# A change to a kernel

A Trainium2 kernel in raw Bass. Each change is traced through the code before it is run; then its result is given, and at the end why.

## The inputs

From the reference program:

~~~python
D_MODEL = 1024
BATCH = 1
SEQ = 512
DEPTH = 2
DEC_BATCH = 1
DEC_SEQ = 32
PAST_LEN = 1024
CHUNK = 64
N_EVEN = (DEPTH + 1) // 2
N_ODD = DEPTH // 2
EPS = 1e-6
A_CHUNK = 128
A_WIDTH = D_MODEL // 2
A_HEADS = 4
A_GROUP = A_WIDTH // A_HEADS
B_HEAD_DIM = 64
B_Q_HEADS = (D_MODEL // 2) // B_HEAD_DIM
B_KV_HEADS = 2
B_GROUPS = B_Q_HEADS // B_KV_HEADS
B_WINDOW = 128
B_WIN_CHUNKS = B_WINDOW // CHUNK
B_QW = B_Q_HEADS * B_HEAD_DIM
B_KW = B_KV_HEADS * B_HEAD_DIM
ROPE_DIMS = B_HEAD_DIM // 4
ROPE_THETA = 500000.0
AB_IN = 2 * A_WIDTH + B_QW + 2 * B_KW
AB_OUT = A_WIDTH + B_QW
C_WINDOWS = (2, 4, 8, 16)
C_GROUPS = len(C_WINDOWS)
C_GROUP = D_MODEL // C_GROUPS
C_HIST = max(C_WINDOWS) - 1
D_FF = -(-8 * D_MODEL // (3 * 256)) * 256
kernel_name = 'hybrid_streaming_encoder_step'
_drawn_inputs = setup_inputs
def setup_inputs(seed: int = 0) -> dict:
    key = jax.random.key(seed)
    ks = jax.random.split(key, 18)
    f32 = jnp.float32
    nrm = lambda k, shape, s: jax.random.normal(k, shape, f32) * s
    return {
        'x_prompt': nrm(ks[0], (BATCH, SEQ, D_MODEL), 1.0),
        'x_sample': nrm(ks[1], (DEC_BATCH, DEC_SEQ, D_MODEL), 1.0),
        'cache_b_k': nrm(ks[2], (N_EVEN, DEC_BATCH, B_WINDOW, B_KV_HEADS, B_HEAD_DIM), 1.0),
        'cache_b_v': nrm(ks[3], (N_EVEN, DEC_BATCH, B_WINDOW, B_KV_HEADS, B_HEAD_DIM), 1.0),
        'state_c_pool': nrm(ks[4], (N_ODD, DEC_BATCH, C_HIST, D_MODEL), 1.0),
        'norm_g': 1.0 + nrm(ks[5], (DEPTH, 4, D_MODEL), 0.05),
        'ab_w_in': nrm(ks[6], (N_EVEN, D_MODEL, AB_IN), D_MODEL ** -0.5),
        'a_ln_g': 1.0 + nrm(ks[7], (N_EVEN, A_WIDTH), 0.05),
        'a_ln_b': nrm(ks[8], (N_EVEN, A_WIDTH), 0.02),
        'a_ws': nrm(ks[9], (N_EVEN, A_HEADS, A_CHUNK, A_CHUNK), A_CHUNK ** -0.5),
        'a_bs': 1.0 + nrm(ks[10], (N_EVEN, A_HEADS, A_CHUNK), 0.05),
        'b_sinks': nrm(ks[11], (N_EVEN, B_Q_HEADS), 0.5),
        'ab_w_out': nrm(ks[12], (N_EVEN, AB_OUT, D_MODEL), AB_OUT ** -0.5),
        'c_w': nrm(ks[13], (N_ODD, C_GROUPS, C_GROUP, C_GROUP), C_GROUP ** -0.5),
        'c_scale': 1.0 + nrm(ks[14], (N_ODD, D_MODEL), 0.05),
        'ffn_w_in': nrm(ks[15], (DEPTH, D_MODEL, 2 * D_FF), D_MODEL ** -0.5),
        'ffn_w_out': nrm(ks[16], (DEPTH, D_FF, D_MODEL), D_FF ** -0.5),
    }
def setup_inputs(seed=0):
    import zlib
    import numpy as np
    out = dict(_drawn_inputs(seed))
    spreads = {}
    factors = {'a_ln_b': 2.956, 'b_sinks': 8.0}
    for name, (base, spread) in spreads.items():
        noise = np.random.default_rng([zlib.crc32(name.encode()), seed]).standard_normal(out[name].shape)
        drawn = base * np.exp(spread * noise) if base else spread * noise
        out[name] = __import__('jax').numpy.asarray(drawn.astype(out[name].dtype))
    for name, factor in factors.items():
        out[name] = (out[name] * factor).astype(out[name].dtype)
    return out
~~~

## The kernel

This version passes the check below. Parts that the changes do not touch are left out, as marked.

~~~python
from contextlib import ExitStack
import concourse.bass as bass
import numpy as np
from concourse import mybir
F32 = mybir.dt.float32
F32R = mybir.dt.float32r
ACT = mybir.ActivationFunctionType
ALU = mybir.AluOpType
AX = mybir.AxisListType
P = 128
D = 1024
KC = D // P
SEQ, DEC, PAST = 512, 32, 1024
TOK = SEQ + DEC
# ... lines 15 to 17 left out
CHUNK = 64
NCH = SEQ // CHUNK
HD = 64
AW = 512
AH = 4
NQ, NKV = 8, 2
ROPE, THETA = 16, 500000.0
WIN = 128
HIST = 15
POOLS = (2, 4, 8, 16)
EPS = 1e-6
MASKED = -1e30
# ... lines 30 to 42 stand in the diff
U_FO = (U_FI[0] + 2 * FC, U_FI[1] + 2 * FC)
U_C = U_FO[0] + 4 * KC
U_END = U_FO[1] + 4 * KC
NRAW, NSPLIT = 2, 4
assert U_C + 4 == U_FI[1]
# ... lines 48 to 60 left out
def shape_constants():
    pos = np.concatenate([np.arange(SEQ), PAST + np.arange(DEC)]).astype(np.float32)
    inv = np.float32(THETA) ** (-np.arange(ROPE // 2, dtype=np.float32) * np.float32(2.0) / np.float32(ROPE))
    ang = (pos[:, None] * inv.astype(np.float32)[None, :]).astype(np.float32)
    cos, sin = np.ones((P, TOK), np.float32), np.zeros((P, TOK), np.float32)
    for p in range(P):
        d = p % HD
# ... lines 68 to 76 stand in the diff
    with ExitStack() as ctx:
        def sb(name, shape, dt=F32, scope=ctx):
            return scope.enter_context(nc.sbuf_tensor(name, shape, dt))
        def sem(name):
            return ctx.enter_context(nc.semaphore(name))
        ps = ctx.enter_context(nc.psum_tensor("ps", [P, 8 * 512], F32))
        def flat(b, c0, n, p=P):
            return ps[0:p, b * 512 + c0:b * 512 + c0 + n]
# ... lines 85 to 89 left out
        xhi = sb("xhi", [P, KC, TOK], F32R)
        with ExitStack() as used:
            xlo = sb("xlo", [P, KC, TOK], F32R, used)
# ... lines 93 to 97 left out
        r_pre = sb("r_pre", [P, TOK])
        acc_post = sb("acc_post", [P, TOK])
        acc_pre = sb("acc_pre", [P, TOK])
        tmp = sb("tmp", [P, 2, TOK])
        tmp2 = sb("tmp2", [P, 2, TOK])
        ident = sb("ident", [P, P])
        gains = sb("gains", [P, 72])
        ssq = sb("ssq", [P, NT])
        rms = sb("rms", [P, NT])
        rstd = sb("rstd", [P, NT])
# ... lines 108 to 110 left out
        def gain(layer, j, k):
            c = (layer * 4 + j) * KC + k
            return gains[:, c:c + 1]
        def scale_c(k):
            return gains[:, 64 + k:65 + k]
        with ExitStack() as ab:
# ... lines 117 to 148 left out
            ln_rstd = ab_sb("ln_rstd", [P, NT])
        with ExitStack() as first:
            x_tok = sb("x_tok", [P, NT, D], F32, first)
            gain_rows = sb("gain_rows", [72, P], F32, first)
            ws = sb("ws", [P, AH, P], F32, first)
            k_cache = sb("k_cache", [CHUNK, P], F32, first)
        with ExitStack() as ffn:
# ... lines 156 to 169 stand in the diff
        w_hi, w_lo, w_used = sem("w_hi"), sem("w_lo"), sem("w_used")
        x_loaded = [sem(f"x_loaded{i}") for i in range(NT)]
# ... lines 172 to 178 stand in the diff
        ws_turned, wm_ready, kc_turned, kc_ready = sem("ws_turned"), sem("wm_ready"), sem("kc_turned"), sem("kc_ready")
        sum_ready, rms_ready, rstd_ready = sem("sum_ready"), sem("rms_ready"), sem("rstd_ready")
# ... lines 181 to 187 stand in the diff
        rope_done, k_s_ready, k_turned, k_out_ready = sem("rope_done"), sem("k_s_ready"), sem("k_turned"), sem("k_out_ready")
        gate_done, gate_biased, sinks_ready = sem("gate_done"), sem("gate_biased"), sem("sinks_ready")
        scored, s_masked, topped, peaked = sem("scored"), sem("s_masked"), sem("topped"), sem("peaked")
        shifted, sink_shifted, exp_done, summed = sem("shifted"), sem("sink_shifted"), sem("exp_done"), sem("summed")
        den_ready, rden_ready, p_ready = sem("den_ready"), sem("rden_ready"), sem("p_ready")
        p_turned, p_t_ready, pv_done, att_hi, att_lo = sem("p_turned"), sem("p_t_ready"), sem("pv_done"), sem("att_hi"), sem("att_lo")
# ... lines 194 to 205 stand in the diff
            rows = ab_w_in[0].rearrange("(k p) n -> p k n", p=P)
            out_rows = ab_w_out[0]
            def raw_free(m):
# ... lines 209 to 212 left out
            for t, (t0, n) in enumerate(TILES):
                src = x_prompt[0, t0:t0 + n, :] if t0 < SEQ else x_sample[0]
                sp.dma_start(x_tok[0:n, t, :], src).then_inc(x_loaded[t], 16)
# ... lines 216 to 239 left out
            for d in range(KC):
                m = U_OUT + d
                raw_free(m)
                dst = tiles(m).rearrange("p (k n) -> p k n", k=KC)
                cols = slice(d * P, (d + 1) * P)
# ... lines 245 to 278 left out
            for t, (t0, n) in enumerate(TILES):
# ... lines 280 to 283 left out
                dst = y_p[0, t0:t0 + n, :] if t0 < SEQ else y_s[0]
# ... lines 285 to 287 left out
        def _(pe):
# ... lines 289 to 304 left out
            def spread(n):
                pe.wait_ge(rstd_ready, n + 1)
                for t, (t0, w) in enumerate(TILES):
                    if n == 0:
                        lhs, rhs = rstd[0:w, t:t + 1].broadcast_to([w, P]), ident[0:w, 0:w]
                    else:
                        lhs, rhs = rstd[:, t:t + 1].broadcast_to([P, P]), ident[:, P - w:P]
                    mm = pe.matmul(flat(6, P + t0, w), lhs, rhs, start=True, stop=True)
                mm.then_inc(rstd_spread, 1)
# ... lines 314 to 374 left out
            for a in range(AH):
                bank = 2 * (a % 2)
# ... lines 377 to 388 left out
            def scores(c):
                bank = 2 + 2 * (c % 2)
# ... lines 391 to 429 left out
            def weigh_values(c):
# ... lines 431 to 440 left out
                for g in range(NKV):
                    cols = slice(g * HD, (g + 1) * HD)
# ... lines 443 to 479 left out
            for j in range(4):
                pe.wait_ge(z_evacuated, j + 1)
                mixer_out(U_OUT + 4 + j, j, 0, False)
            def ffn_layer(layer, n_post):
                base = U_FI[layer]
                xb = 8 * (2 * layer + 1)
                for k in range(KC):
                    pe.wait_ge(x_lo, xb + k + 1)
                    for j in range(3):
                        if k == 0:
                            pe.wait_ge(w_lo, base + j + 1)
                        mm = both_halves(2 * j, base + j, k, xhi, xlo, k, k == 0, k == KC - 1)
                        if k == KC - 1:
                            mm.then_inc(w_used, 1)
                pe.wait_ge(pre_added, 8 * (n_post // 2 + 1))
# ... lines 495 to 501 stand in the diff
                with pe.Fori(1, FC // 2) as i:
                    for j in range(4):
                        pe.wait_ge(w_lo, i * 4 + (base + j + 1))
                        if j % 2 == 0:
                            pe.wait_ge(gu_scaled, i * 2 + (FC * layer + j // 2 - 1))
                        for k in range(KC):
                            mm = both_halves(2 * j, base + j, k, xhi, xlo, k, k == 0, k == KC - 1)
# ... lines 509 to 511 left out
                with pe.Fori(0, KC // 2) as i:
                    for d in range(2):
                        pe.wait_ge(z_evacuated, i * 2 + (8 * (2 * layer + 1) + d - 1))
# ... lines 515 to 522 left out
                sum_squares(n_post + 2, acc_post)
                spread(n_post + 2)
            pe.wait_ge(acc_added, 8)
# ... lines 526 to 544 stand in the diff
                s = m % NSPLIT
# ... lines 546 to 558 stand in the diff
                        w = slice(k * 2 * P + o * P, k * 2 * P + (o + 1) * P)
                        mm = product(flat(bank + b, 0, HALF), whi[:, s, w], wlo[:, s, w],
                                     xhi[:, 2 * g + k, c], xlo[:, 2 * g + k, c], k == 0, k == 1)
                if o:
# ... lines 563 to 568 stand in the diff
            ffn_layer(1, 5)
# ... lines 570 to 576 stand in the diff
                        mm.then_inc(y_turned, 1)
            pe.wait_ge(y_ready_act, 1)
            for k in range(KC):
                mm = pe.transpose(flat(0, k * P, P, DEC), h[:, k, SEQ:TOK], ident[:, :])
            mm.then_inc(y_turned, 1)
        @block.scalar
        def _(act):
            def hi_part(m, i=0, step=0):
# ... lines 585 to 592 left out
                act.activation(whi[:, m % NSPLIT, 0:n], raw[:, m % NRAW, 0:n], ACT.Copy).then_inc(w_hi, 1)
            def root(n):
                if n == 0:
                    act.wait_ge(x_squared, NT)
                    src = ssq[:, :]
                else:
                    act.wait_ge(sum_ready, n)
# ... lines 600 to 606 stand in the diff
            act.dma_start(ident[:, :], constants[:, 0:P]).then_inc(ident_loaded, 16)
            act.dma_start(gain_rows[0:64, :], norm_g.rearrange("l j (k p) -> (l j k) p", p=P)).then_inc(gains_loaded, 16)
            act.dma_start(gain_rows[64:72, :], c_scale[0].rearrange("(k p) -> k p", p=P)).then_inc(gains_loaded, 16)
# ... lines 610 to 612 left out
            act.dma_start(cossin[:, :, :], constants[:, P:P + 2 * TOK].rearrange("p (a n) -> p a n", a=2)).then_inc(rope_loaded, 16)
# ... lines 614 to 620 left out
            act.activation(gains[:, :], flat(7, 0, 72), ACT.Copy).then_inc(gains_ready, 1)
            act.wait_ge(gains_ready, 1)
            for k in range(KC):
# ... lines 624 to 626 left out
                act.activation(xhi[:, k, :], h[:, k, :], ACT.Copy, scale=gain(0, 0, k)).then_inc(x_hi, 1)
# ... lines 628 to 637 left out
            act.wait_ge(rstd_ready, 1)
# ... lines 639 to 672 left out
            def attended_hi(c):
                act.wait_ge(pv_done, c + 1)
                cols, src = attended(c)
                act.activation(yhi[:, 4:8, cols], src, ACT.Copy).then_inc(att_hi, 1)
# ... lines 677 to 696 left out
            for t in range(AH):
                act.wait_ge(ya_ready, t + 1)
                act.activation(yhi[:, t, :], gated[:, t, :], ACT.Copy).then_inc(ya_hi, 1)
            def evacuate_z(s, n, chunk, i, step, bank, used, scale=1.0):
# ... lines 701 to 705 left out
                elif 8 * s + n >= 2:
                    act.wait_ge(acc_added, 8 * s + n - 1)
                act.activation(halves(tmp2[:, n % 2, :]), pair(bank), ACT.Square, scale=scale).then_inc(z_evacuated, 1)
            for d in range(KC):
# ... lines 710 to 716 stand in the diff
                for k in range(KC):
                    act.wait_ge(h_added, 8 * s + k + 1)
                    if split is not None:
                        act.activation(xhi[:, k, :], h[:, k, :], ACT.Copy, scale=split(k)).then_inc(x_hi, 1)
                    if k == 0:
                        act.activation(acc_pre[:, :], h[:, k, :], ACT.Square).then_inc(h_squared, 1)
                    else:
# ... lines 724 to 731 stand in the diff
                warm(ACT.Silu)
                act.wait_ge(out_stored, 16 * MIXER_STORES[layer])
                base = U_FI[layer]
                def tiles_pair(i, following, i2, step2):
                    for f in range(2):
                        act.wait_ge(gu_scaled, i * 2 + (FC * layer + f + 1))
                        act.activation(tmp2[:, 0, :], tmp[:, 0, :], ACT.Silu).then_inc(silu_done, 1)
                        hi_part(following + 2 * f, i2, step2)
                        act.wait_ge(m_ready, i * 2 + (FC * layer + f + 1))
                        act.activation(mhi[:, bass.ds(i * 2 + f, 1), :].rearrange("p o n -> p (o n)"), tmp2[:, 1, :],
                                       ACT.Copy).then_inc(m_hi, 1)
# ... lines 743 to 761 left out
                def evacuate_z_loop(s, d, i, bank, used):
                    act.wait_ge(w_used, i * 8 + used)
                    act.activation(halves(z[:, bass.ds(i * 2 + d, 1), :].rearrange("p o n -> p (o n)")), pair(bank), ACT.Copy)
                    act.wait_ge(acc_added, i * 2 + (8 * s + d - 1))
                    act.activation(halves(tmp2[:, d, :]), pair(bank), ACT.Square).then_inc(z_evacuated, 1)
                with act.Fori(0, KC // 2 - 1) as i:
                    chunks_pair(i, False)
# ... lines 769 to 795 stand in the diff
                    act.wait_ge(w_used, U_C + j + 1)
                act.activation(halves(z_pool[:, c, :]), pair(bank), ACT.Copy, scale=scale_c(c))
                act.wait_ge(acc_added, 16 + e - 1)
# ... lines 799 to 804 stand in the diff
            root(7)
            keep_spread(7, r_post)
            for t, (t0, n) in enumerate(TILES):
                if t % 2 == 0:
                    act.wait_ge(y_turned, t + 1)
                    act.activation(y_tok[0:n, t, :], flat(0 if t == NT - 1 else 2 * t, 0, D, n), ACT.Copy)\
                        .then_inc(y_ready_act, 1)
        @block.vector
        def _(dve):
            def lo_part(m, i=0, step=0):
                dve.wait_ge(w_hi, i * step + (m + 1) if step else m + 1)
                s, n = m % NSPLIT, unit_columns(m)
                dve.tensor_tensor(wlo[:, s, 0:n], raw[:, m % NRAW, 0:n], whi[:, s, 0:n].bitcast(F32), ALU.subtract)\
                    .then_inc(w_lo, 1)
            def invert(n):
                dve.wait_ge(rms_ready, n + 1)
                dve.reciprocal(rstd[:, :], rms[:, :]).then_inc(rstd_ready, 1)
            dve.memset(wm_t[CHUNK:P, :, 0:CHUNK], 0.0)
            dve.memset(v_s[DEC:CHUNK, :], 0.0).then_inc(set_gaps, 1)
            for k in range(KC + 1):
                if k < KC:
                    dve.wait_ge(x_turned, k + 1)
                    dve.tensor_copy(h[:, k, :], flat(2 * (k % 4), 0, TOK)).then_inc(h_first, 1)
                if k >= 1:
                    dve.wait_ge(x_hi, k)
                    dve.scalar_tensor_tensor(xlo[:, k - 1, :], h[:, k - 1, :], gain(0, 0, k - 1),
                                             xhi[:, k - 1, :].bitcast(F32), ALU.mult, ALU.subtract).then_inc(x_lo, 1)
                if k in (2, 5):
                    lo_part(k // 3)
# ... lines 834 to 841 stand in the diff
            dve.tensor_copy(sink_p[CHUNK:P, :], sinks[CHUNK:P, 1:NQ:2])
            for a in range(4):
                op = dve.tensor_copy(sink_s[a * DEC:(a + 1) * DEC, :], sinks[a * DEC:(a + 1) * DEC, a:NQ:4])
            op.then_inc(sinks_ready, 1)
            for t, (t0, n) in enumerate(TILES):
# ... lines 847 to 854 left out
            dve.tensor_tensor(v_t[:, :, :], flat(5, 0, 512).rearrange("p (j n) -> p j n", j=4),
                              rstd[:, 0:4].unsqueeze(2).broadcast_to([P, 4, P]), ALU.mult).then_inc(v_evacuated, 1)
            dve.tensor_scalar(v_s[0:DEC, :], flat(4, 0, P, DEC), rstd[0:DEC, 4:5], None, ALU.mult).then_inc(v_evacuated, 1)
# ... lines 858 to 861 left out
            for t, (t0, n) in enumerate(TILES):
                dve.tensor_scalar(va[0:n, t, :], va[0:n, t, :], mean_var[0:n, t, 0:1], ln_rstd[0:n, t:t + 1],
                                  ALU.subtract, ALU.mult).then_inc(va_normed, 1)
# ... lines 865 to 867 left out
            def rope_parts(r):
# ... lines 869 to 871 left out
                elif r == 0:
                    dve.wait_ge(x_lo, KC)
                src = pair((6, 0, 2, 4, 6)[r])
                dve.stream_shuffle(halves(tmp[:, r % 2, :]), src, swap).then_inc(rope_swapped, 1)
                dve.tensor_tensor(halves(tmp2[:, r % 2, :]), src, halves(cossin[:, 0, :]), ALU.mult).then_inc(rope_cosined, 1)
            def rope_sum(r):
# ... lines 878 to 885 left out
                dst = q_r[:, 0:4 * SEQ].rearrange("p (c t q) -> p c t q", c=NCH, t=4)[:, :, t, :]
# ... lines 887 to 905 left out
            def bias_gate(a):
                dve.wait_ge(gate_done, a + 1)
                bank = 2 * (a % 2)
# ... lines 909 to 917 left out
            def shift(c):
# ... lines 919 to 922 left out
                dst = s_sb[:, b, 0:n * P].rearrange("p (c s) -> p c s", c=n)[:, :, 0:w]
                srcs = [flat(2 + 2 * (c % 2) + g, 0, npg * P).rearrange("p (c s) -> p c s", c=npg)[:, :, 0:w]
                        for g in range(NKV)]
                scale = SCALE
# ... lines 927 to 929 left out
                if c == NCH:
# ... lines 931 to 934 left out
                    srcs, scale = [dst[:, g:g + 1, :] for g in range(NKV)], 1.0
# ... lines 936 to 956 left out
            def attended_lo(c):
                n = DEC if c == NCH else CHUNK
                cols, src = slice(c * CHUNK, c * CHUNK + n), flat(7, 0, 4 * n).rearrange("p (t q) -> p t q", t=4)
                dve.wait_ge(att_hi, c + 1)
                dve.tensor_tensor(ylo[:, 4:8, cols], src, yhi[:, 4:8, cols].bitcast(F32), ALU.subtract).then_inc(att_lo, 1)
            def evacuate_u(t):
                dve.wait_ge(w_used, U_IN + 11 + t)
                dve.tensor_tensor(halves(u_raw[:, t, :]), pair(0), halves(r_pre[:, :]), ALU.mult).then_inc(u_evacuated, 1)
# ... lines 965 to 979 left out
            for t in range(AH):
                dve.wait_ge(ya_hi, t + 1)
                dve.tensor_tensor(ylo[:, t, :], gated[:, t, :], yhi[:, t, :].bitcast(F32), ALU.subtract).then_inc(ya_lo, 1)
            def add_squares(s, n, slot, i=0, step=0):
                if step:
                    dve.wait_ge(z_evacuated, i * step + (8 * s + n + 1))
                    dve.wait_ge(acc_added, i * step + (8 * s + n))
                else:
                    dve.wait_ge(z_evacuated, 8 * s + n + 1)
                    if 8 * s + n:
                        dve.wait_ge(acc_added, 8 * s + n)
                dve.tensor_tensor(acc_post[:, :], acc_post[:, :], tmp2[:, slot, :], ALU.add).then_inc(acc_added, 1)
            dve.wait_ge(acc_zeroed, 1)
            for d in range(KC):
                if d < KC - 1:
                    lo_part(U_OUT + 4 + d)
# ... lines 996 to 1002 stand in the diff
                                             ALU.mult, ALU.subtract).then_inc(x_lo, 1)
                for k in range(KC):
                    if 8 * s + k >= 2:
                        dve.wait_ge(h_added, 8 * s + k - 1)
                    dve.tensor_tensor(tmp[:, k % 2, :], (z_pool if s == 2 else z)[:, k, :], r_post[:, :], ALU.mult).then_inc(z_scaled, 1)
                    if k and split:
                        lo(k - 1)
                    dve.wait_ge(z_scaled, 8 * s + k + 1)
                    dve.scalar_tensor_tensor(h[:, k, :], tmp[:, k % 2, :], gain(layer, post, k), h[:, k, :],
                                             ALU.mult, ALU.add).then_inc(h_added, 1)
                    if k == 5 and late is not None:
                        lo_part(late)
                if split:
# ... lines 1016 to 1022 stand in the diff
                def tiles_pair(i, following, i2, step2, looped):
                    for f in range(2):
                        at = (lambda v: i * 2 + (fb + f + v))
                        gate, up = pair(4 * f), pair(4 * f + 2)
                        r = halves(r_pre[:, :])
# ... lines 1028 to 1030 left out
                        dve.tensor_tensor(halves(tmp[:, 1, :]), up, r, ALU.mult).then_inc(gu_scaled, 1)
                        lo_part(following + 2 * f, i2, step2)
                        dve.wait_ge(silu_done, at(1))
                        dve.tensor_tensor(tmp2[:, 1, :], tmp2[:, 0, :], tmp[:, 1, :], ALU.mult).then_inc(m_ready, 1)
# ... lines 1035 to 1051 left out
                for d in range(2):
                    for j in range(4):
                        m = base + 8 * (KC // 2 - 1) + 4 * d + j + 4
                        if m < U_END and not (d == 1 and j == 3):
                            lo_part(m)
                    add_squares(s, KC - 2 + d, d)
            residual(0, 0, 1, (8, lambda k: gain(0, 2, k)), U_OUT + 11)
# ... lines 1059 to 1117 stand in the diff
            for t in (1, 3):
                dve.wait_ge(y_turned, t + 1)
                dve.tensor_copy(y_tok[:, t, :], flat(2 * t, 0, D)).then_inc(y_ready_dve, 1)
        @block.gpsimd
        def _(pool):
# ... lines 1123 to 1128 left out
            pool.memset(mask_s[:, DEC:CHUNK], MASKED).then_inc(set_sample, 1)
# ... lines 1130 to 1132 left out
            for t, (t0, n) in enumerate(TILES):
                pool.wait_ge(va_normed, t + 1)
                pool.tensor_tensor(va[0:n, t, :], va[0:n, t, :], ln_gb[0:n, 0, :], ALU.mult).then_inc(va_scaled, 1)
            for t, (t0, n) in enumerate(TILES):
                pool.wait_ge(va_scaled, t + 1)
                pool.tensor_tensor(va[0:n, t, :], va[0:n, t, :], ln_gb[0:n, 1, :], ALU.add).then_inc(va_ready, 1)
            pool.wait_ge(va_ready, NT)
            pool.dma_start(av_s[0, 0].rearrange("t h c -> t (h c)"), va[0:DEC, NT - 1, :]).then_inc(out_stored, 16)
            pool.wait_ge(v_evacuated, 2)
            pool.dma_start(bv_p[0, 0].rearrange("t g d -> t (g d)"), v_t[:, 3, :]).then_inc(out_stored, 16)
            pool.dma_start(bv_s[0, 0].rearrange("t g d -> t (g d)"), v_s[0:DEC, :]).then_inc(out_stored, 16)
            pool.wait_ge(rope_scaled, 2)
            for r in range(5):
                pool.wait_ge(rope_swapped, r + 1)
                pool.tensor_tensor(tmp[:, r % 2, :], tmp[:, r % 2, :], cossin[:, 1, :], ALU.mult).then_inc(rope_sined, 1)
                if r == 1:
                    pool.wait_ge(rope_done, 1)
                    pool.tensor_copy(k_s[:, 0:DEC], k_r[:, SEQ:TOK]).then_inc(k_s_ready, 1)
            pool.wait_ge(k_out_ready, 1)
            pool.dma_start(bk_p[0, 0].rearrange("t g d -> t (g d)"), k_out[:, 0, :]).then_inc(out_stored, 16)
            pool.dma_start(bk_s[0, 0].rearrange("t g d -> t (g d)"), k_out[0:DEC, 1, :]).then_inc(out_stored, 16)
            for c in range(NCH + 1):
# ... lines 1155 to 1158 left out
                pool.tensor_tensor(p, p, rden[:, b, 0:n].unsqueeze(2).broadcast_to([P, n, w]), ALU.mult).then_inc(p_ready, 1)
            for t in range(AH):
                pool.wait_ge(u_gelu, t + 1)
                pool.wait_ge(gate_biased, t + 1)
                pool.tensor_tensor(gated[:, t, :], gated[:, t, :], u_raw[:, t, :], ALU.mult).then_inc(ya_ready, 1)
            def add_squares(s):
                pool.wait_ge(h_squared, 8 * s + 1)
                pool.sem_inc(pre_added, 1)
                for k in range(1, KC):
                    pool.wait_ge(h_squared, 8 * s + k + 1)
                    pool.wait_ge(pre_added, 8 * s + k)
                    pool.tensor_tensor(acc_pre[:, :], acc_pre[:, :], tmp2[:, k % 2, :], ALU.add).then_inc(pre_added, 1)
            def zero_sum(n):
                pool.wait_ge(sum_ready, n)
                pool.memset(acc_post[:, :], 0.0).then_inc(acc_zeroed, 1)
# ... lines 1174 to 1201 stand in the diff
_INS = ["x_prompt", "x_sample", "cache_b_k", "cache_b_v", "state_c_pool", "norm_g", "ab_w_in", "a_ln_g", "a_ln_b",
        "a_ws", "a_bs", "b_sinks", "ab_w_out", "c_w", "c_scale", "ffn_w_in", "ffn_w_out"]
_OUTS = [(1, SEQ, D), (1, DEC, D), (1, 1, WIN, NKV, HD), (1, 1, WIN, NKV, HD), (1, 1, HIST, D),
         (1, 1, DEC, NKV, HD), (1, 1, DEC, NKV, HD), (1, 1, HIST, D), (1, 1, DEC, AH, P)]
def kernel(**inputs):
# ... lines 1207 to 1213 left out
    for name, a in named:
        arrays[f"in_{name}_dram"] = a
        args.append(nc.dram_tensor(f"in_{name}_dram", a.shape, _mybir.dt.from_np(a.dtype), kind="ExternalInput").ap())
    for i, shape in enumerate(_OUTS):
        args.append(nc.dram_tensor(f"out_{i}_dram", shape, _mybir.dt.float32, kind="ExternalOutput").ap())
# ... lines 1219 to 1221 left out
~~~

## The check

Each version is built for the chip and then run in the instruction-level simulator with its race detector on. The run must end, and the outputs must be finite and agree with the reference within bounds. A version can fail by a data race, a semaphore race, a deadlock, NaN or inf, wrong values, a read of memory that it has not written, or a refusal by the build. The simulator fills memory that was never written with NaN and refuses most reads of bytes that still belong to an earlier tile.

## Change 1, to the kernel above

~~~diff
--- before.py
+++ after.py
@@ -30,13 +30,11 @@
 SCALE = HD ** -0.5
 TILES = [(t * P, P) for t in range(SEQ // P)] + [(SEQ, DEC)]
 NT = len(TILES)
-EXT = HIST + SEQ + HIST + DEC
-EXP, EXS = HIST, 2 * HIST + SEQ
+BAND = P + HIST
 PIECES = ((0, 6), (6, 12), (12, 17), (17, 22))
 MIXER_STORES = (5, 7)
 OUT_BANKS = (2, 4, 6, 0)
-GROUPS = (1, 0, 3, 2)
-POOL_ORDER = (4, 5, 2, 3, 0, 1, 6, 7)
+GROUPS = (0, 1, 2, 3)
 U_IN = 0
 U_OUT = U_IN + 14
 U_FI = (U_OUT + 8, U_OUT + 8 + 2 * FC + 4 * KC + 4)
@@ -68,9 +66,19 @@
         if d < ROPE:
             cos[p] = np.cos(ang[:, d % (ROPE // 2)])
             sin[p] = np.sin(ang[:, d % (ROPE // 2)]) * (-1.0 if d < ROPE // 2 else 1.0)
-    inverse = np.stack([1.0 / np.minimum(np.arange(16) + 1, w) for w in POOLS]).astype(np.float32)
-    return np.concatenate([np.eye(P, dtype=np.float32), cos, sin,
-                           np.broadcast_to(inverse.reshape(1, -1), (P, 64))], axis=1)
+    return np.concatenate([np.eye(P, dtype=np.float32), cos, sin, pooling_matrices()], axis=1)
+def pooling_matrices():
+    j, i = np.arange(P)[:, None], np.arange(BAND)[None, :]
+    first, later, sample, history = [], [], [], []
+    for w in POOLS:
+        inside = (j <= i) & (j > i - w)
+        first.append(inside / np.minimum(i + 1, w) - (i == j))
+        later.append(inside / w - (i == j))
+        own = np.zeros((P, DEC))
+        own[P - DEC:] = later[-1][:DEC, :DEC]
+        sample.append(own)
+        history.append((j < HIST) * (j - HIST > i[:, :HIST] - w) / w)
+    return np.concatenate(first + later + sample + history, axis=1).astype(np.float32)
 def build(nc, x_prompt, x_sample, cache_k, cache_v, state, norm_g, ab_w_in, ln_g, ln_b, a_ws, a_bs, b_sinks,
           ab_w_out, c_w, c_scale, ffn_w_in, ffn_w_out, constants,
           y_p, y_s, bk_p, bv_p, cp_p, bk_s, bv_s, cp_s, av_s):
@@ -156,14 +164,16 @@
             mhi = sb("mhi", [P, FC, TOK], F32R, ffn)
             mlo = sb("mlo", [P, FC, TOK], F32R, ffn)
         with ExitStack() as pool_scope:
-            ext = sb("ext", [P, KC, EXT], F32, pool_scope)
-            win = [[sb(f"win{a}{b}", [P, 2, EXT], F32, pool_scope) for b in range(2)] for a in range(2)]
-            dif = sb("dif", [P, 2, 2, TOK], F32, pool_scope)
+            h_tok = sb("h_tok", [P, NT, D], F32, pool_scope)
             z_pool = sb("z_pool", [P, KC, TOK], F32, pool_scope)
             hist = sb("hist", [HIST, D], F32, pool_scope)
-            pool_out = sb("pool_out", [HIST, 2, D], F32, pool_scope)
-            early = sb("early", [P, 2, 16], F32, pool_scope)
-            inverse = sb("inverse", [P, 4, 16], F32, pool_scope)
+            pool_out = sb("pool_out", [P, 2, D], F32, pool_scope)
+            gain_diag = sb("gain_diag", [P, KC, P], F32, pool_scope)
+            band = sb("band", [P, 2, 4, BAND], F32, pool_scope)
+            band_s = sb("band_s", [P, 4, DEC], F32, pool_scope)
+            band_h = sb("band_h", [P, 4, HIST], F32, pool_scope)
+            band_r = sb("band_r", [P, NT - 1, 4, BAND], F32, pool_scope)
+            band_s_r = sb("band_s_r", [P, 4, DEC], F32, pool_scope)
         with ExitStack() as end:
             y_tok = sb("y_tok", [P, NT, D], F32, end)
         w_loaded = [sem(f"w_loaded{i}") for i in range(NRAW)]
@@ -172,7 +182,7 @@
         ident_loaded, gains_loaded, rope_loaded = sem("ident_loaded"), sem("gains_loaded"), sem("rope_loaded")
         ws_loaded, bs_loaded, ln_loaded = sem("ws_loaded"), sem("bs_loaded"), sem("ln_loaded")
         sinks_loaded, kc_loaded, vc_loaded = sem("sinks_loaded"), sem("kc_loaded"), sem("vc_loaded")
-        hist_loaded, inverse_loaded = sem("hist_loaded"), sem("inverse_loaded")
+        hist_loaded, band_loaded = sem("hist_loaded"), sem("band_loaded")
         set_up, set_sample, set_stats, set_gaps = sem("set_up"), sem("set_sample"), sem("set_stats"), sem("set_gaps")
         gains_turned, gains_ready = sem("gains_turned"), sem("gains_ready")
         x_turned, h_first, x_squared = sem("x_turned"), sem("h_first"), sem("x_squared")
@@ -181,7 +191,7 @@
         rstd_spread, r_ready = sem("rstd_spread"), sem("r_ready")
         z_evacuated, acc_zeroed, acc_added = sem("z_evacuated"), sem("acc_zeroed"), sem("acc_added")
         z_scaled, h_added, h_squared, pre_added = sem("z_scaled"), sem("h_added"), sem("h_squared"), sem("pre_added")
-        normed, x_hi, x_lo = sem("normed"), sem("x_hi"), sem("x_lo")
+        x_hi, x_lo = sem("x_hi"), sem("x_lo")
         va_gelu, va_stats, va_bn, ln_rms_ready = sem("va_gelu"), sem("va_stats"), sem("va_bn"), sem("ln_rms_ready")
         ln_rstd_ready, va_normed, va_scaled, va_ready = sem("ln_rstd_ready"), sem("va_normed"), sem("va_scaled"), sem("va_ready")
         v_evacuated, rope_swapped, rope_sined, rope_cosined = sem("v_evacuated"), sem("rope_swapped"), sem("rope_sined"), sem("rope_cosined")
@@ -194,12 +204,13 @@
         u_evacuated, u_gelu, ya_ready, ya_hi, ya_lo = sem("u_evacuated"), sem("u_gelu"), sem("ya_ready"), sem("ya_hi"), sem("ya_lo")
         v_ready, rope_scaled = sem("v_ready"), sem("rope_scaled")
         gu_scaled, silu_done, m_ready, m_hi, m_lo = sem("gu_scaled"), sem("silu_done"), sem("m_ready"), sem("m_hi"), sem("m_lo")
-        ext_zeroed, hist_turned, hist_ready, ext_ready = sem("ext_zeroed"), sem("hist_turned"), sem("hist_ready"), sem("ext_ready")
-        ext_turned, pool_out_ready, win_dve, win_pool = sem("ext_turned"), sem("pool_out_ready"), sem("win_dve"), sem("win_pool")
-        dif_early, dif_ready, win_read = sem("dif_early"), sem("dif_ready"), sem("win_read")
+        diag_ready, h_turned, h_tok_ready = sem("diag_ready"), sem("h_turned"), sem("h_tok_ready")
+        band_dve, band_act, pooled, pool_out_ready = sem("band_dve"), sem("band_act"), sem("pooled"), sem("pool_out_ready")
         pool_first = sem("pool_first")
         y_turned, y_ready_act, y_ready_dve = sem("y_turned"), sem("y_ready_act"), sem("y_ready_dve")
         y_stored, out_stored = sem("y_stored"), sem("out_stored")
+        def spreads(n):
+            return n + 1 if n < 4 else n
         block = ctx.enter_context(nc.Block())
         @block.sync
         def _(sp):
@@ -495,7 +506,7 @@
                 sum_squares(n_post + 1, acc_pre)
                 spread(n_post + 1)
                 pe.wait_ge(w_lo, base + 4)
-                pe.wait_ge(r_ready, n_post + 2)
+                pe.wait_ge(r_ready, spreads(n_post + 1))
                 for k in range(KC):
                     mm = both_halves(6, base + 3, k, xhi, xlo, k, k == 0, k == KC - 1)
                 mm.then_inc(w_used, 1)
@@ -526,19 +537,40 @@
             sum_squares(1, acc_post)
             spread(1)
             ffn_layer(0, 1)
-            pe.wait_ge(hist_loaded, 16)
             for k in range(KC):
-                mm = pe.transpose(flat(0, 16 * k, HIST), hist[:, k * P:(k + 1) * P], ident[0:HIST, 0:HIST])
-            mm.then_inc(hist_turned, 1)
+                pe.wait_ge(h_added, 8 + k + 1)
+                if k == 0:
+                    pe.wait_ge(diag_ready, 1)
+                if k >= 3:
+                    pe.wait_ge(h_tok_ready, k - 2)
+                for t in range(NT):
+                    c = t * P if t < NT - 1 else TOK - P
+                    mm = pe.matmul(flat(2 * (k % 3), t * P, P), h[:, k, c:c + P], gain_diag[:, k, :],
+                                   start=True, stop=True)
+                mm.then_inc(h_turned, 1)
             pe.wait_ge(pre_added, 16)
             sum_squares(4, acc_pre)
-            spread(4)
-            pe.wait_ge(ext_ready, KC)
-            for b, c in ((2, EXP + SEQ - HIST), (4, EXT - HIST)):
-                for k in range(KC):
-                    mm = pe.transpose(flat(b, k * P, P, HIST), ext[:, k, c:c + HIST], ident[:, :])
-            mm.then_inc(ext_turned, 1)
-            for e in range(2 * len(GROUPS)):
+            def pool_chunk(n):
+                g = GROUPS[n // 2]
+                c = 2 * g + n % 2
+                bank = 2 * (n % 2)
+                cols = slice(c * P, (c + 1) * P)
+                if n == 0:
+                    pe.wait_ge(h_tok_ready, KC)
+                    pe.wait_ge(hist_loaded, 16)
+                    pe.wait_ge(band_dve, 1)
+                    pe.wait_ge(band_act, 1)
+                if n >= 2:
+                    pe.wait_ge(x_lo, 16 + n - 1)
+                for t in range(NT - 1):
+                    pe.matmul(flat(bank, t * P, P), h_tok[:, t, cols], band_r[:, t, g, 0:P], start=True, stop=t == 0)
+                    if t:
+                        pe.matmul(flat(bank, t * P, HIST), h_tok[:, t - 1, cols], band_r[:, t - 1, g, P:BAND],
+                                  start=False, stop=True)
+                pe.matmul(flat(bank, SEQ, DEC), h_tok[:, NT - 1, cols], band_s_r[:, g, :], start=True, stop=False)
+                pe.matmul(flat(bank, SEQ, HIST), hist[:, cols], band_h[0:HIST, g, :], start=False, stop=True)\
+                    .then_inc(pooled, 1)
+            def pool_product(e):
                 j, o = divmod(e, 2)
                 g = GROUPS[j]
                 m = U_C + j
@@ -546,13 +578,9 @@
                 if o == 0:
                     pe.wait_ge(w_lo, m + 1)
                     pe.wait_ge(x_lo, 16 + 2 * (j + 1))
-                bank = (0, 6, 2, 4)[e % 4]
-                if e == 0:
-                    pe.wait_ge(hist_ready, 1)
-                if e == 2:
-                    pe.wait_ge(pool_out_ready, 1)
-                if e >= 4:
-                    pe.wait_ge(z_evacuated, 16 + e - 3)
+                bank = 4 + 2 * o
+                if e >= 2:
+                    pe.wait_ge(z_evacuated, 16 + e - 1)
                 for b in range(2):
                     c = slice(b * HALF, (b + 1) * HALF)
                     for k in range(2):
@@ -563,6 +591,13 @@
                     mm.then_inc(w_used, 1)
                 else:
                     mm.then_inc(pool_first, 1)
+            for j in range(len(GROUPS) + 1):
+                for o in range(2):
+                    if j < len(GROUPS):
+                        pool_chunk(2 * j + o)
+                for o in range(2):
+                    if j:
+                        pool_product(2 * (j - 1) + o)
             pe.wait_ge(acc_added, 24)
             sum_squares(5, acc_post)
             spread(5)
@@ -570,7 +605,7 @@
             for k in range(KC):
                 pe.wait_ge(h_added, 24 + k + 1)
                 if k == 0:
-                    pe.wait_ge(r_ready, 8)
+                    pe.wait_ge(r_ready, spreads(7))
                 for t in range(NT - 1):
                     mm = pe.transpose(flat(2 * t, k * P, P), h[:, k, t * P:(t + 1) * P], ident[:, :])
                     if k == KC - 1:
@@ -600,7 +635,7 @@
                     src = flat(6, 0, NT)
                 act.activation(rms[:, :], src, ACT.Sqrt, scale=1.0 / D, bias=eps[:, :]).then_inc(rms_ready, 1)
             def keep_spread(n, dst):
-                act.wait_ge(rstd_spread, n + 1)
+                act.wait_ge(rstd_spread, spreads(n))
                 act.activation(dst[:, :], flat(6, P, TOK), ACT.Copy).then_inc(r_ready, 1)
             def warm(func):
                 act.activation(warmed[:, :], eps[:, :], func)
@@ -710,7 +745,7 @@
                 evacuate_z(0, d, d, 0, 0, OUT_BANKS[d % 4], U_OUT + d + 1)
                 if d < KC - 1:
                     hi_part(U_OUT + 4 + d)
-            def residual(s, split, late):
+            def residual(s, split, late, follow=None):
                 warm(ACT.Sqrt)
                 root(2 * s + 1)
                 keep_spread(2 * s + 1, r_post)
@@ -724,8 +759,12 @@
                         if k >= 3:
                             act.wait_ge(pre_added, 8 * s + k - 1)
                         act.activation(tmp2[:, k % 2, :], h[:, k, :], ACT.Square).then_inc(h_squared, 1)
+                    if follow and k:
+                        follow(k - 1)
                     if k == 4 and late is not None:
                         hi_part(late)
+                if follow:
+                    follow(KC - 1)
             def ffn_layer(layer, n_post):
                 root(n_post + 1)
                 keep_spread(n_post + 1, r_pre)
@@ -769,27 +808,21 @@
                 chunks_pair(KC // 2 - 1, True)
             residual(0, lambda k: gain(0, 2, k), U_OUT + 11)
             ffn_layer(0, 1)
-            residual(1, None, U_C + 3)
-            act.wait_ge(hist_turned, 1)
-            act.activation(ext[:, :, EXS - HIST:EXS], flat(0, 0, P).rearrange("p (k n) -> p k n", k=KC)[:, :, 0:HIST],
-                           ACT.Copy).then_inc(hist_ready, 1)
+            def keep_turned_h(k):
+                act.wait_ge(h_turned, k + 1)
+                act.activation(h_tok[:, :, k * P:(k + 1) * P], flat(2 * (k % 3), 0, NT * P).rearrange("p (t n) -> p t n", t=NT),
+                               ACT.Copy).then_inc(h_tok_ready, 1)
+            residual(1, None, U_C + 3, keep_turned_h)
             root(4)
-            keep_spread(4, r_pre)
-            for n, k in enumerate(POOL_ORDER):
-                act.wait_ge(normed, n + 1)
-                g = gain(1, 0, k)
-                act.activation(ext[:, k, EXP:EXP + SEQ], tmp[:, n % 2, 0:SEQ], ACT.Copy, scale=g)
-                act.activation(ext[:, k, EXS:EXT], tmp[:, n % 2, SEQ:TOK], ACT.Copy, scale=g).then_inc(ext_ready, 1)
-            act.wait_ge(ext_turned, 1)
-            act.activation(pool_out[:, 0, :], flat(2, 0, D, HIST), ACT.Copy)
-            act.activation(pool_out[:, 1, :], flat(4, 0, D, HIST), ACT.Copy).then_inc(pool_out_ready, 1)
-            for j, g in enumerate(GROUPS):
-                act.wait_ge(dif_ready, j + 1)
-                act.activation(xhi[:, 2 * g:2 * g + 2, :], dif[:, j % 2, :, :], ACT.Copy).then_inc(x_hi, 2)
-            for e in range(2 * len(GROUPS)):
+            act.wait_ge(band_loaded, 48)
+            act.wait_ge(rstd_ready, 5)
+            for t in (2, 3):
+                op = act.activation(band_r[:, t, :, :], band[:, 1, :, :], ACT.Copy, scale=rstd[:, t:t + 1])
+            op.then_inc(band_act, 1)
+            def pool_evacuate(e):
                 j, o = divmod(e, 2)
                 c = 2 * GROUPS[j] + o
-                bank = (0, 6, 2, 4)[e % 4]
+                bank = 4 + 2 * o
                 if o == 0:
                     act.wait_ge(pool_first, j + 1)
                 else:
@@ -799,6 +832,15 @@
                 act.activation(halves(tmp2[:, e % 2, :]), pair(bank), ACT.Square, scale=scale_c(c)).then_inc(z_evacuated, 1)
                 if o and j < 3:
                     hi_part(U_FI[1] + j)
+            for j in range(len(GROUPS) + 1):
+                for o in range(2):
+                    if j < len(GROUPS):
+                        n = 2 * j + o
+                        act.wait_ge(pooled, n + 1)
+                        act.activation(xhi[:, 2 * GROUPS[j] + o, :], flat(2 * o, 0, TOK), ACT.Copy).then_inc(x_hi, 1)
+                for o in range(2):
+                    if j:
+                        pool_evacuate(2 * (j - 1) + o)
             residual(2, lambda k: gain(1, 2, k), U_FI[1] + 3)
             ffn_layer(1, 5)
             warm(ACT.Sqrt)
@@ -834,8 +876,6 @@
             lo_part(2)
             lo_part(3)
             invert(0)
-            def normalise(n, k):
-                dve.tensor_tensor(tmp[:, n % 2, :], h[:, k, :], r_pre[:, :], ALU.mult).then_inc(normed, 1)
             lo_part(4)
             dve.wait_ge(sinks_loaded, 16)
             dve.tensor_copy(sink_p[0:CHUNK, :], sinks[0:CHUNK, 0:NQ:2])
@@ -996,7 +1036,7 @@
                 add_squares(0, d, d % 2)
             def residual(s, layer, post, split, late):
                 invert(2 * s + 1)
-                dve.wait_ge(r_ready, 2 * s + 2)
+                dve.wait_ge(r_ready, spreads(2 * s + 1))
                 def lo(k):
                     dve.wait_ge(x_hi, split[0] + k + 1)
                     dve.scalar_tensor_tensor(xlo[:, k, :], h[:, k, :], split[1](k), xhi[:, k, :].bitcast(F32),
@@ -1016,7 +1056,7 @@
                     lo(KC - 1)
             def ffn_layer(layer, n_post):
                 invert(n_post + 1)
-                dve.wait_ge(r_ready, n_post + 2)
+                dve.wait_ge(r_ready, spreads(n_post + 1))
                 dve.wait_ge(out_stored, 16 * MIXER_STORES[layer])
                 base = U_FI[layer]
                 fb = FC * layer
@@ -1059,59 +1099,24 @@
             ffn_layer(0, 1)
             residual(1, 0, 3, None, U_C + 3)
             invert(4)
-            dve.wait_ge(r_ready, 5)
-            for n, k in enumerate(POOL_ORDER):
-                if n >= 2:
-                    dve.wait_ge(ext_ready, n - 1)
-                normalise(n, k)
-            windows_dve = 0
-            dve.wait_ge(hist_ready, 1)
-            dve.wait_ge(ext_zeroed, 1)
-            dve.wait_ge(inverse_loaded, 16)
-            pool_count = 0
-            for j, g in enumerate(GROUPS):
-                w = POOLS[g]
-                pairs = slice(2 * g, 2 * g + 2)
-                if g != 2:
-                    dve.wait_ge(ext_ready, max(POOL_ORDER.index(2 * g), POOL_ORDER.index(2 * g + 1)) + 1)
-                    src, lead = ext[:, pairs, :], 1
-                    for level in range(g + 1):
-                        dst = win[0][level % 2][:, :, :]
-                        if level:
-                            dve.wait_ge(win_dve, windows_dve)
-                        elif j:
-                            dve.wait_ge(win_read, j)
-                            dve.wait_ge(dif_early, j)
-                        dve.tensor_tensor(dst[:, :, 2 * lead - 1:EXT], src[:, :, 2 * lead - 1:EXT],
-                                          src[:, :, lead - 1:EXT - lead], ALU.add).then_inc(win_dve, 1)
-                        windows_dve += 1
-                        src, lead = dst, 2 * lead
-                    dve.wait_ge(win_dve, windows_dve)
-                    total = src
-                else:
-                    pool_count += g + 1
-                    dve.wait_ge(win_pool, pool_count)
-                    total = win[1][g % 2][:, :, :]
-                if j >= 2:
-                    dve.wait_ge(x_hi, 16 + 2 * (j - 1))
-                out = dif[:, j % 2, :, :]
-                dve.tensor_tensor(early[:, :, :], total[:, :, EXP:EXP + 16],
-                                  inverse[:, g:g + 1, :].broadcast_to([P, 2, 16]), ALU.mult).then_inc(dif_early, 1)
-                dve.scalar_tensor_tensor(out[:, :, 16:SEQ], total[:, :, EXP + 16:EXP + SEQ], 1.0 / w,
-                                         ext[:, pairs, EXP + 16:EXP + SEQ], ALU.mult, ALU.subtract)
-                dve.scalar_tensor_tensor(out[:, :, SEQ:TOK], total[:, :, EXS:EXT], 1.0 / w,
-                                         ext[:, pairs, EXS:EXT], ALU.mult, ALU.subtract).then_inc(win_read, 1)
-                dve.wait_ge(dif_early, j + 1)
-                dve.tensor_tensor(out[:, :, 0:16], early[:, :, :], ext[:, pairs, EXP:EXP + 16], ALU.subtract)\
-                    .then_inc(dif_ready, 1)
-                dve.wait_ge(x_hi, 16 + 2 * (j + 1))
-                dve.wait_ge(dif_ready, j + 1)
-                dve.tensor_tensor(xlo[:, pairs, :], out, xhi[:, pairs, :].bitcast(F32), ALU.subtract).then_inc(x_lo, 2)
+            dve.wait_ge(band_loaded, 48)
+            dve.wait_ge(rstd_ready, 5)
+            for t in range(2):
+                dve.tensor_scalar(band_r[:, t, :, :], band[:, t, :, :], rstd[:, t:t + 1], None, ALU.mult)
+            dve.tensor_scalar(band_s_r[:, :, :], band_s[:, :, :], rstd[:, NT - 1:NT], None, ALU.mult).then_inc(band_dve, 1)
             dve.wait_ge(acc_zeroed, 3)
-            for e in range(2 * len(GROUPS)):
-                add_squares(2, e, e % 2)
-                if e % 2 and e // 2 < 3:
-                    lo_part(U_FI[1] + e // 2)
+            for j in range(len(GROUPS) + 1):
+                for o in range(2):
+                    if j < len(GROUPS):
+                        c = 2 * GROUPS[j] + o
+                        dve.wait_ge(x_hi, 16 + 2 * j + o + 1)
+                        dve.tensor_tensor(xlo[:, c, :], flat(2 * o, 0, TOK), xhi[:, c, :].bitcast(F32), ALU.subtract)\
+                            .then_inc(x_lo, 1)
+                for o in range(2):
+                    if j:
+                        add_squares(2, 2 * (j - 1) + o, o)
+                if 1 <= j <= 3:
+                    lo_part(U_FI[1] + j - 1)
             residual(2, 1, 1, (24, lambda k: gain(1, 2, k)), U_FI[1] + 3)
             ffn_layer(1, 5)
             residual(3, 1, 3, None, None)
@@ -1174,28 +1179,26 @@
             add_squares(0)
             zero_sum(1)
             pool.wait_ge(w_used, U_FO[0] + 4 * KC)
+            c = (4 + 0) * KC
+            pool.tensor_tensor(gain_diag[:, :, :], ident[:, :].unsqueeze(1).broadcast_to([P, KC, P]),
+                               gains[:, c:c + KC].unsqueeze(2).broadcast_to([P, KC, P]), ALU.mult).then_inc(diag_ready, 1)
             pool.dma_start(hist[:, :], state[0, 0]).then_inc(hist_loaded, 16)
-            pool.dma_start(inverse[:, :, :].rearrange("p g n -> p (g n)"), constants[:, P + 2 * TOK:]).then_inc(inverse_loaded, 16)
-            pool.memset(ext[:, :, 0:HIST], 0.0).then_inc(ext_zeroed, 1)
+            c = P + 2 * TOK
+            for dst in (band[:, :, :, :].rearrange("p e g n -> p (e g n)"), band_s[:, :, :].rearrange("p g n -> p (g n)"),
+                        band_h[:, :, :].rearrange("p g n -> p (g n)")):
+                n = dst.shape[1]
+                pool.dma_start(dst, constants[:, c:c + n]).then_inc(band_loaded, 16)
+                c += n
             zero_sum(3)
             add_squares(1)
-            done = 0
-            pool.wait_ge(hist_ready, 1)
-            pool.wait_ge(ext_zeroed, 1)
-            for g in (2,):
-                pool.wait_ge(ext_ready, max(POOL_ORDER.index(2 * g), POOL_ORDER.index(2 * g + 1)) + 1)
-                src, lead = ext[:, 2 * g:2 * g + 2, :], 1
-                for level in range(g + 1):
-                    dst = win[1][level % 2][:, :, :]
-                    if level:
-                        pool.wait_ge(win_pool, done)
-                    pool.tensor_tensor(dst[:, :, 2 * lead - 1:EXT], src[:, :, 2 * lead - 1:EXT],
-                                       src[:, :, lead - 1:EXT - lead], ALU.add).then_inc(win_pool, 1)
-                    done += 1
-                    src, lead = dst, 2 * lead
+            pool.wait_ge(h_tok_ready, KC)
+            pool.wait_ge(rstd_ready, 5)
+            for i, t in enumerate((NT - 2, NT - 1)):
+                op = pool.tensor_scalar(pool_out[P - 32:P, i, :], h_tok[P - 32:P, t, :], rstd[P - 32:P, t:t + 1], None, ALU.mult)
+            op.then_inc(pool_out_ready, 1)
             pool.wait_ge(pool_out_ready, 1)
-            pool.dma_start(cp_p[0, 0], pool_out[:, 0, :]).then_inc(out_stored, 16)
-            pool.dma_start(cp_s[0, 0], pool_out[:, 1, :]).then_inc(out_stored, 16)
+            pool.dma_start(cp_p[0, 0], pool_out[P - HIST:P, 0, :]).then_inc(out_stored, 16)
+            pool.dma_start(cp_s[0, 0], pool_out[P - HIST:P, 1, :]).then_inc(out_stored, 16)
             pool.wait_ge(out_stored, 16 * MIXER_STORES[1])
             add_squares(2)
             zero_sum(5)
~~~

### Trace

1. Hunks in order.
- Constants: `BAND` = 143, `GROUPS` = (0,1,2,3); `EXT`, `POOL_ORDER` go.
- `pooling_matrices`: first, later, sample, history; 2·572+128+60 columns.
- `pool_scope`: new `h_tok`, `gain_diag`, `band*`; `pool_out` on 128 partitions.
- Semaphores: new `band_loaded`, `diag_ready`, `h_turned`, `h_tok_ready`, `band_dve`, `band_act`, `pooled`; helper `spreads`.
- PE: `r_ready` waits through `spreads`; `h` turned through `gain_diag` into banks 0–5; `spread(4)` removed; `pool_chunk` in banks 0–3; `pool_product` in pairs 4, 6.
- ACT: `keep_spread` through `spreads`; `follow` hook; `band_r[2:4]`; `xhi` from PSUM; `pool_evacuate`.
- DVE: `normalise` and windows removed; `band_r[0:2]`, `band_s_r`; `xlo` from PSUM.
- Pool: `gain_diag`, three band DMAs, `pool_out` on partitions 96–127.

2. Does `spreads` count right? The old waits were n+1 for spread n. With `spread(4)` and `keep_spread(4)` gone, spreads 5, 6, 7 are the 5th, 6th, 7th increments, and `spreads(n)` = n for n ≥ 4. Checks: `spreads(2)`=3 (old 3), `spreads(6)`=6 (old 7), `spreads(7)`=7 (old 8), DVE residual s=2 waits 5. All are reachable and exact.

3. What else did `spread(4)` carry? Its first line `pe.wait_ge(rstd_ready, 5)`, which implies `root(4)` had read bank 6. `pool_chunk(0)` waits `band_dve` and `band_act`, both issued after `wait_ge(rstd_ready, 5)`. So `pool_product(1)` into bank 6 comes after that read. Covered.

4. Space. Per partition: `h_tok` 20480, `z_pool` 17408, `hist` 4096, `pool_out` 8192, `gain_diag` 4096, `band` 4576, `band_s` 512, `band_h` 240, `band_r` 9152, `band_s_r` 512, total 69264 B. The `ffn` scope, with 22 chunks as `PIECES` ends, holds 2·22·544·4 = 95744 B in the same region, so the peak is unchanged.

5. Aliasing with `mhi`/`mlo`. Pool waits `w_used ≥ U_FO[0] + 4*KC` before `gain_diag` and the DMAs. `h_tok` is written after `h_turned`, which follows PE's layer-0 FFN. For the second FFN, ACT and DVE wait `out_stored ≥ 16*7`, which covers the `pool_out` stores, and PE's pool reads precede `pooled`. Both directions are ordered.

6. Turning `h`. Trip k writes `flat(2*(k%3), t*128, 128)`: k=0 banks 0,1; k=1 banks 2,3; k=2 banks 4,5; k=3 banks 0,1 after `h_tok_ready ≥ 1`; k=7 banks 2,3 after `h_tok_ready ≥ 5`, the copy of k=4. Tile 4 takes tokens 416..543, so the sample sits in rows 96..127. Can `start=True` at t=1 harm t=0? The Trainium skill, "PSUM — Partial Sum Buffer", states that the first-matmul flag clears bits and not data, and nothing accumulates here. Earlier FFN results in these banks: `h_added ≥ 9` follows `r_ready`, after all evacuations. Deadlock: ACT `follow(k-1)` waits `h_turned ≥ k`, PE needs `h_added 8+k` and `h_tok_ready k-3`, both earlier. ACT's wait on `pre_added` needs only earlier squares. `sum_squares(4)` in bank 6 lies outside banks 0–5.

7. Does `rstd` match the token rows? In `spread`, n ≠ 0 uses `rstd[:, t]` with `ident[:, P - w:P]`, so the sample statistics sit in rows 96..127 of column 4, the same rows as `h_tok` tile 4. `own[P - DEC:]` puts the sample band there, zero elsewhere. Rows 0..95 hold tokens 416..511 times zero. The sums behind `rstd[0:96, 4]` come from omitted `sum_squares`; the printed `spread` already reads all 128 rows in a matmul and `invert` writes all of them, so they are finite. `band_r` scales row j (source token) by its own `rstd`, which is the needed normalisation, diagonal term included.

8. Band values. `band` is "(e g n)": e=0 first, e=1 later. DVE takes `band[:, t]` for t=0,1; ACT takes `band[:, 1]` for t=2,3. Spill columns i=128..142: `min(i+1, w)` = w, and j > i−w selects the tail of the previous tile. History: row j has position j−15, included when j−15 > i−w, with 1/w; for w=16, i=0, j=0: −15 > −16 holds; for i=15 none is needed. Sample count is w. `gains` column 32 equals `gain(1,0,0)`. DMA offsets 572·2, 128, 60 match the concatenation.

9. Accumulation in `pool_chunk`. At t=1: `start=True` clears the bank's bits and sets columns 128..255; the spill with `start=False` adds to 128..142. t=2 clears again, after t=1 is complete. Sample: `flat(bank, 512, 32)` in the next bank starts, the history matmul (K=15, 128 output partitions) adds into its first 15 columns. Is that a row-tile conflict? Both begin at partition 0, row position 0, so the tiles overlap and are not distinct rows. The same page's rule on two open groups is respected: one group is open at a time.

10. Banks 0–3 hand-over. Chunk 0 waits `h_tok_ready ≥ 8`, all turned copies read. `x_lo` is 16 before the pool (FFN base `xb` = 8, then 24). Chunk n ≥ 2 waits `16+n−1`: n=2 needs 17, the DVE read of chunk 0; n=7 needs 22, the read of chunk 5 in banks 2,3. ACT and DVE on one bank: DVE waits `x_hi ≥ 16+n+1`, after ACT's copy completes; ACT's next read uses the other pair. No collision. `xhi` overwrite follows PE's FFN reads via `pooled`.

11. `pool_product`. e=0 in pair(4) comes after `h_tok_ready 8`, with `x_lo ≥ 18`. e=2 waits `z_evacuated ≥ 17`, the square of e=0, issued after the copy on ACT; e=7 waits 22, evacuation of e=5. If `pair(6)` reaches bank 7, the old table used bank 6 in the same way. Interleave: PE chunks 0,1,2,3, products 0,1, chunks 4,5. Chunk 4 needs `x_lo 19`; DVE at j=1 does lo 2,3 before `add_squares` 0,1. DVE at j=2 needs `x_hi` 21, from ACT after evacuations 0,1, which need `acc_added ≥ 15, 16`, already met. Evacuation 2 needs 17, given at DVE j=1. `hi_part(U_FI[1])` follows evacuation 1, once `w_used` has passed unit `U_C`; `lo_part` follows at j=1. Weights `U_C..U_C+3` are split earlier. How unit j maps to group g in the weight load is left out; `GROUPS` is the only order constant printed. No cycle.

12. Removed waits. `normalise` used `tmp` and `r_pre`; nothing now reads `r_pre` until `keep_spread(6)`. `rstd` overwrite by `invert(5)`: DVE and ACT reads precede `band_*`, hence PE's sums. Pool's read of `rstd` precedes `pool_out_ready`; is `invert(5)` ordered after it? Pool's `zero_sum(3)` precedes that read, and `add_squares(2)` comes after `invert(5)`. DVE: `invert(5)` waits `rms_ready 6` ← `sum_ready` ← `acc_added 24` ← `acc_zeroed 3`. The `out_stored` wait on DVE and ACT comes only in `ffn_layer(1, 5)`, after `invert(6)` too. PE's old `pool_out_ready` wait is removed. No printed line makes DVE, ACT or PE wait on anything Pool does between `pool.wait_ge(rstd_ready, 5)` and `invert(5)`; weight loads are on SP. So `pool.tensor_scalar(..., rstd[P - 32:P, t:t + 1], ...)` and `dve.reciprocal(rstd[:, :], ...)` are unordered.

13. The same Pool wait: `rstd_ready ≥ 5` can be met by increment 5 or later, and increment 6 is not ordered with it; monotone, so the data hazard is the substance.

14. Legality. fp32 matmuls, Pool on SBUF only, its `pool_out` multiplies at partition 96 for all operands, DVE with one PSUM input: all legal.

15. Weighing. Counts, values and banks hold. One gap stands: Pool's read of `rstd` against DVE's write in `invert(5)`. In time Pool is far ahead, so values stay right, but no semaphore chain orders the pair, and the omitted lines are unchanged code. The forecast is a data race on `rstd`.

Verdict before the run: it fails with a data race (chance of passing: 14 in 100).

### Result

The version failed with a data race.

~~~text
RaceCondition: Single-core race (core 0)
WRITE(rstd) without proper synchronization with prior op READ(rstd) which is Pool instruction #70, but this WRITE is only synchronized with Pool instructions through #69.
Prior Instruction I-5560 :  PL TensorScalarPtr wait:S[rstd_ready]>=5 out=[dt.float32@pool_out_set+196608:[[2048, 32], [1, 1024]]] in=[dt.float32@h_tok_set+494592:[[5120, 32], [1, 1024]], dt.float32@rstd_set+483:[[5, 32], [1, 1]]] op0=AluOpType.mult reverse0=False op1=AluOpType.bypass reverse1=False apply_transpose=False is_tensor_scalar_addr=False is_scalar_tensor_tensor=False is_tensor_tensor_scan=False negate_second_output=False 
Current Instruction I-5159 : DVE Reciprocal wait:S[rms_ready]>=6 out=[dt.float32@rstd_set:[[5, 128], [1, 5]]] in=[dt.float32@rms_set:[[5, 128], [1, 5]]]  update:S[rstd_ready]++1
~~~

## Trying a fix

Step 12 already found this: Pool instruction #70, a `tensor_scalar` behind `rstd_ready` >= 5, reads `rstd`, and the DVE Reciprocal of `invert(5)`, behind `rms_ready` >= 6, overwrites it knowing Pool only through #69. DVE has to wait for `pool_out_ready`, which follows both Pool reads.

~~~diff
--- before.py
+++ after.py
@@ -1118,4 +1118,5 @@
                 if 1 <= j <= 3:
                     lo_part(U_FI[1] + j - 1)
+            dve.wait_ge(pool_out_ready, 1)
             residual(2, 1, 1, (24, lambda k: gain(1, 2, k)), U_FI[1] + 3)
             ffn_layer(1, 5)
~~~

`pool_out_ready` rises once, on the second Pool multiply, so the wait covers both reads before `invert(5)`. Pool gets there from `add_squares(1)`, `h_tok_ready` 8 and `rstd_ready` 5, none of which needs DVE beyond this point, so no cycle arises. Counts and space stay the same. The PE and ACT reads already reach DVE through `sum_ready` and `rms_ready`. The remaining risk is a second fault hidden behind this race, in the new banding or the reused FFN memory. Chance of passing: 85 in 100.

The patched version passed the check.

The run confirms that the DVE wait closes the pair and that no second fault lay behind it; the patched version was not run on a chip. It cures the fault. One increment on the second Pool multiply is enough for both reads, since each Q7 core takes its instructions in order. Given up is only that `invert(5)` may run before Pool has scaled `pool_out`. The same wait on ACT before its `residual(2, ...)` would order the pair too, since `invert(5)` waits for the `rms_ready` increment of `root(5)`; that variant was not run.

## Why change 1 failed

The rule is that a write must be ordered by semaphores after every earlier read of those bytes on another engine. The Trainium skill, "Trainium Architecture — The Big Picture", says engines synchronize only through semaphores and calls unsynchronized access a real hazard. Before the change no printed GpSimdE line read `rstd`.

On a chip the gap is real; a late read would scale `cp_p` and `cp_s` by the wrong norm's `rstd`, though the pooling matmuls lie between (not run).

The trace in hindsight. The forecast of the trace was right, and step 12 decided it. Step 7 rested on the left-out `sum_squares`, step 11 on the left-out weight load and the span of `pair(6)`. The patched version changes none of these and passes in the simulator, which settles those doubts for the check, along with the counts of steps 2 and 10. Step 13's side doubt on `pool.wait_ge(rstd_ready, 5)` closes too: increment 6 comes after the five increments that the wait counts, which is enough, and in the patched version it also follows the wait itself. Step 15's "values stay right" is a guess on timing, not run.

To carry over. When a change gives a reused statistics buffer such as `rstd` a reader on a further engine, find the buffer's next write and check that its wait chain contains an increment issued on completion of that read, or of a later instruction on the same compute engine that completes only after it. A semaphore that only the reading engine waits on orders nothing for the writer by itself; a later increment of that engine must reach the writer.
